# A change to a kernel

A Trainium2 kernel in Tile. Each change is traced through the code before it is run; then its result is given, and at the end why.

## The inputs

From the reference program:

~~~python
D_MODEL = 1024
BATCH = 1
SEQ = 256
DEPTH = 1
MIX_WIDTH = D_MODEL
MLA_WIDTH = MIX_WIDTH // 2
RET_WIDTH = MIX_WIDTH - MLA_WIDTH
MLA_HEADS = 4
MLA_NOPE_DIM = 128
MLA_ROPE_DIM = 64
MLA_QK_DIM = MLA_NOPE_DIM + MLA_ROPE_DIM
MLA_V_DIM = MLA_WIDTH // MLA_HEADS
MLA_Q_RANK = 256
MLA_KV_RANK = 128
Q_BLOCK = 128
RET_HEADS = 4
RET_HEAD_DIM = RET_WIDTH // RET_HEADS
RET_CHUNK = 128
MEM_TOKENS = 256
CROSS_HEADS = 4
CROSS_HEAD_DIM = D_MODEL // CROSS_HEADS
N_GROUPS = 4
EXPERTS_PER_GROUP = 8
N_EXPERTS = N_GROUPS * EXPERTS_PER_GROUP
TOP_K = 2
EXPERT_FF = 256
ROPE_BASE = 10000.0
EPS = 1e-6
NEG_INF = -1e30
IN_SPLITS = (MLA_Q_RANK, MLA_KV_RANK, MLA_ROPE_DIM, RET_WIDTH, RET_WIDTH, RET_WIDTH, RET_WIDTH)
IN_COLS = sum(IN_SPLITS)
DEPTH_2 = 2
HEAD_DIM = 64
FOX_HEADS = 8
FOX_WIDTH = FOX_HEADS * HEAD_DIM
POOL_GROUPS = 4
POOL_WINDOWS = (2, 4, 8, 16)
POOL_WIDTH = D_MODEL - FOX_WIDTH
POOL_GROUP_DIM = POOL_WIDTH // POOL_GROUPS
RWKV_HEADS = D_MODEL // HEAD_DIM
def setup_inputs(seed=0):
    out = dict(first_inputs(seed))
    for name, value in second_inputs(seed + 1).items():
        if name != "x":
            out[name + "_2"] = value
    return out
def setup_inputs(seed=0):
    import zlib
    import numpy as np
    out = dict(_drawn_inputs(seed))
    spreads = {}
    factors = {'mla_q_norm_g': 7.082,
     'mla_kv_norm_g': 8.0,
     'mla_q_qk_g': 8.0,
     'mla_k_qk_g': 8.0,
     'ret_gn_g': 13.815,
     'cross_norm_g': 8.0,
     'mem_norm_g': 4.01,
     'cross_q_qk_g': 4.271,
     'cross_k_qk_g': 4.673,
     'hy_f_bias_2': 21.808,
     'hy_q_gain_2': 118.944,
     'hy_k_gain_2': 123.4,
     'rw_k_k_2': 200.0,
     'rw_ln_b_2': 200.0,
     'moe_norm_g': 8.0,
     'router_b_group': 8.0,
     'router_b_expert': 8.0,
     'ffn_norm_2': 3.246,
     'hy_pool_scale_2': 33.063,
     'rw_w0_2': 3.654,
     'rw_w1_2': 8.0,
     'rw_w2_2': 8.0,
     'rw_a0_2': 2.776,
     'rw_a1_2': 3.354,
     'rw_a2_2': 3.321,
     'rw_k_a_2': 20.662,
     'rw_r_k_2': 2.979,
     'rw_ln_w_2': 44.842}
    for name, (base, spread) in spreads.items():
        noise = np.random.default_rng([zlib.crc32(name.encode()), seed]).standard_normal(out[name].shape)
        drawn = base * np.exp(spread * noise) if base else spread * noise
        out[name] = __import__('jax').numpy.asarray(drawn.astype(out[name].dtype))
    for name, factor in factors.items():
        out[name] = (out[name] * factor).astype(out[name].dtype)
    return out
~~~

## The kernel

This version passes the check below. Parts that the changes do not touch are left out, as marked.

~~~python
import math
from contextlib import ExitStack
import numpy as np
import concourse.bass as bass
import concourse.tile as tile
from concourse import mybir
F32 = mybir.dt.float32
F32R = mybir.dt.float32r
I32 = mybir.dt.int32
AF = mybir.ActivationFunctionType
ALU = mybir.AluOpType
AX = mybir.AxisListType
PSUM = bass.MemoryType.PSUM
P = 128
D = 1024
T = 256
NEG = -1e30
EPS = 1e-6
NRAW = 5
CW = 1024
def make_consts():
    c = {}
# ... lines 23 to 27 left out
    c["invf"] = np.tile(np.concatenate(inv)[None, :], (P, 1)).astype(f32)
# ... lines 29 to 36 left out
    c["iota"] = np.tile(np.concatenate([np.arange(32), 4 - np.arange(4), 8 - np.arange(8)])[None, :], (P, 1)).astype(f32)
# ... lines 38 to 40 left out
    tt = np.arange(T)
# ... lines 42 to 65 left out
class Feat:
    def __init__(self, b, nk, tag, bufs):
        self.h = []
        for k in range(0, nk, 4):
            n = min(4, nk - k)
            self.h.append(
                [
                    b.pp.tile([P, n * T], F32R, tag=f"{tag}{s}", bufs=bufs, name=b.nm(tag)).rearrange("p (k c) -> p k c", k=n)
                    for s in range(2)
                ]
            )
    def k(self, k, lo=0, hi=T):
        return [self.h[k // 4][s][:, k % 4, lo:hi] for s in range(2)]
    def blk(self, k, n, lo=0, hi=T):
        return [self.h[k // 4][s][:, k % 4 : k % 4 + n, lo:hi] for s in range(2)]
class FeatView:
    def __init__(self, f, k0):
        self.f, self.k0 = f, k0
    def k(self, k, lo=0, hi=T):
        return self.f.k(self.k0 + k, lo, hi)
class Block:
    def __init__(self, ctx, tc, I, C, out, dbg=None, phases="ABCDEFG"):
        self.ctx, self.tc, self.nc, self.I, self.C, self.out = ctx, tc, tc.nc, I, C, out
        self.dbg = dbg or {}
        e = ctx.enter_context
        self.cp = e(tc.tile_pool(name="cp", bufs=1))
        self.wp = e(tc.tile_pool(name="wp", bufs=1))
        self.ap = e(tc.tile_pool(name="ap", bufs=1))
        self.small = e(tc.tile_pool(name="small", bufs=1))
        self.pa = e(tc.tile_pool(name="pa", bufs=4, space=PSUM))
        self.pb = e(tc.tile_pool(name="pb", bufs=4, space=PSUM))
# ... lines 97 to 100 left out
        if "A" in phases or "B" in phases:
            with tc.tile_pool(name="pM", bufs=1) as self.pm:
                if "A" in phases:
                    with tc.tile_pool(name="pA", bufs=1) as self.pp:
                        x = self.phase_a(x, "B" in phases)
                    self.dump("xA", x)
                if "B" in phases:
                    with tc.tile_pool(name="pB", bufs=1) as self.pp:
# ... lines 109 to 112 left out
        if "C" in phases:
            with tc.tile_pool(name="pC", bufs=1) as self.pp:
                x = self.phase_c(x)
            self.dump("xC", x)
        for l, (a, b) in enumerate(("DE", "FG")):
            if a in phases:
                with tc.tile_pool(name="p" + a, bufs=1) as self.pp:
                    x = (self.phase_d, self.phase_f)[l](x)
                self.dump("x" + a, x)
            if b in phases:
                with tc.tile_pool(name="p" + b, bufs=1) as self.pp:
                    x = self.ffn(x, l)
                self.dump("x" + b, x)
        if out is not None:
            ov = out[0].rearrange("(t p) d -> p t d", p=P)
            for t in range(2):
                for c in range(2):
                    self.nc.sync.dma_start(ov[:, t, c * 512 : (c + 1) * 512], x[:, t, c * 512 : (c + 1) * 512])
    def nm(self, s="t"):
        self.n += 1
        return f"{s}_{self.n}"
    def t(self, shape, tag, bufs=1, dt=F32):
        pool = self.small if shape[-1] * (shape[1] if len(shape) > 2 else 1) <= 32 else self.pp
        return pool.tile(list(shape), dt, tag=tag, bufs=bufs, name=self.nm(tag))
    def s2(self, n, p=P):
        return self.pp.tile([P, 512], F32, tag="s2", bufs=self.n2, name=self.nm("s2"))[:p, :n]
    def s4(self, n, p=P):
        return self.pp.tile([P, 1024], F32, tag="s4", bufs=self.n4, name=self.nm("s4"))[:p, :n]
    def psa(self, w=512):
        return self.pa.tile([P, 512], F32, tag="acc", name=self.nm("acc"))[:, :w]
    def psb(self, w=512, p=P):
        return self.pb.tile([P, 512], F32, tag="ps", name=self.nm("ps"))[:p, :w]
    def dump(self, name, ap):
        if name in self.dbg:
            self.nc.sync.dma_start(self.dbg[name], ap)
    def dump_tm(self, name, ap, dst=None):
        if name in self.dbg:
            self.nc.sync.dma_start(self.dbg[name].rearrange("(t p) n -> p t n", p=P), ap)
    def mm(self, out, lhsT, rhs, start, stop):
        self.nc.tensor.matmul(out, lhsT, rhs, start=start, stop=stop, skip_group_check=True)
    def mm3(self, out, a, b, start, stop):
        self.mm(out, a[0], b[0], start, False)
        self.mm(out, a[0], b[1], False, False)
        self.mm(out, a[1], b[0], False, stop)
    def tr(self, out, in_):
        k = in_.shape[0]
        self.nc.tensor.transpose(out, in_, self.ident[:k, :k])
    def act(self, out, in_, func=AF.Copy, **kw):
        self.nc.scalar.activation(out, in_, func, **kw)
    def tt(self, out, a, b, op):
        self.nc.vector.tensor_tensor(out, a, b, op)
    def stt(self, out, a, s, b, op0=ALU.mult, op1=ALU.mult):
        self.nc.vector.scalar_tensor_tensor(out, a, s, b, op0, op1)
    def ts(self, out, a, s1, s2=None, op0=ALU.mult, op1=None):
        if op1 is None:
            self.nc.vector.tensor_scalar(out, a, s1, None, op0)
        else:
            self.nc.vector.tensor_scalar(out, a, s1, s2, op0, op1)
    def rstd(self, ssq, scale, eps, bufs=2):
        n = ssq.shape[1]
        v = self.t([P, 16], "rs_v", 4)[:, :n]
        self.ts(v, ssq, scale, eps, ALU.mult, ALU.add)
        r = self.t([P, 16], "rs_r", 6)[:, :n]
        self.nc.gpsimd.tensor_tensor(r, v, self.mhalf[:, :n], ALU.pow)
        return r
    def split(self, src, tag="f", bufs=2):
        shape = list(src.shape)
        n = int(np.prod(shape[1:]))
        a = self.pp.tile([P, n], F32R, tag=tag + "1", bufs=bufs, name=self.nm(tag))
        b = self.pp.tile([P, n], F32R, tag=tag + "2", bufs=bufs, name=self.nm(tag))
        if len(shape) == 3:
            a = a.rearrange("p (a b) -> p a b", a=shape[1])
            b = b.rearrange("p (a b) -> p a b", a=shape[1])
        self.split_to(a, b, src)
        return a, b
    def split_to(self, a, b, src):
        self.nc.scalar.copy(a, src)
        self.tt(b, src, a.bitcast(F32), ALU.subtract)
    def vec_b(self, ap, n, tag="vb", bufs=1):
        v = self.pp.tile([P, n], F32, tag=tag, bufs=bufs, name=self.nm(tag))
        self.nc.gpsimd.dma_start(v, ap.partition_broadcast(P))
        return v
    def wchunk(self, w, k0, nk, c0, ncol):
        r = self.wp.tile([P, CW], F32, tag="w", bufs=NRAW, name=self.nm("w"))
        r = r[:, : nk * ncol].rearrange("p (k c) -> p k c", k=nk)
        self.nc.sync.dma_start(r, w[k0 * P : (k0 + nk) * P, c0 : c0 + ncol].rearrange("(k p) c -> p k c", p=P))
        return r
    def wsplit(self, r):
# ... lines 201 to 203 left out
        for k0 in range(0, nk, step):
            n = min(step, nk - k0)
            w = max(self.sw, ncol)
            ab = [
                self.pp.tile([P, w], F32R, tag=f"w{s}", bufs=self.nw, name=self.nm("ws"))[: r.shape[0], : n * ncol].rearrange("p (k c) -> p k c", k=n)
# ... lines 209 to 212 left out
        return out
    def lin_tm(self, f, w, c0, ncol, nk, evac):
        ps = [self.psa(ncol) for _ in range(2)]
        step = min(nk, CW // ncol)
        for k0 in range(0, nk, step):
            kk = min(step, nk - k0)
            w12 = self.wsplit(self.wchunk(w, k0, kk, c0, ncol))
            for k in range(kk):
                for t in range(2):
                    self.mm3(
                        ps[t],
                        f.k(k0 + k, t * P, (t + 1) * P),
                        w12[k],
                        k0 + k == 0,
                        k0 + k == nk - 1,
                    )
        for t in range(2):
            evac(t, ps[t])
    def consts(self):
        nc = self.nc
        self.k = {}
        for name in ("ident", "causal", "invf"):
            a = self.C[name]
            tl = self.cp.tile(list(a.shape), F32, name="c_" + name)
            nc.scalar.dma_start(tl, a)
            self.k[name] = tl
        self.ident = self.k["ident"]
        self.mhalf = self.cp.tile([P, 16], F32, name="mhalf")
        nc.vector.memset(self.mhalf, -0.5)
    def load_x(self):
        x = self.ap.tile([P, 2, D], F32, tag="x", bufs=1, name=self.nm("x"))
        self.nc.sync.dma_start(x, self.I["x"][0].rearrange("(t p) d -> p t d", p=P))
        return x
    def to_fm(self, src, nk, f, t, k0=0):
        for b in range(0, nk, 4):
            m = min(4, nk - b)
            ps = self.psb(m * P)
            for j in range(m):
                self.tr(ps[:, j * P : (j + 1) * P], src[:, (b + j) * P : (b + j + 1) * P])
            pv = ps.rearrange("p (k c) -> p k c", k=m)
            self.split_to(*f.blk(k0 + b, m, t * P, (t + 1) * P), pv)
    def new_f(self, nk=8, tag="f", bufs=None):
        return Feat(self, nk, tag, bufs or self.nf)
    def norm_fm(self, x, gain, n=D):
        gb = self.vec_b(gain, n)
        f = self.new_f(n // P)
        for t in range(2):
            sq = self.pp.tile([P, D], F32, tag="junk", bufs=1, name=self.nm("junk"))[:, :n]
            ss = self.t([P, 1], "ss", 4)
            self.act(sq, x[t], AF.Square, accum_out=ss)
            r = self.rstd(ss, 1.0 / n, EPS)
            xn = self.s4(n)
            self.stt(xn, x[t], r, gb)
            self.to_fm(xn, n // P, f, t)
        return f
    def ssq_heads(self, src, H, W):
        sq = (self.s2 if H * W <= 512 else self.s4)(H * W).rearrange("p (h w) -> p h w", h=H)
        self.act(sq, src, AF.Square)
        ss = self.t([P, 16], "ssh", 4)[:, :H]
        self.nc.vector.tensor_reduce(ss, sq, AX.X, ALU.add)
        return ss
# ... lines 274 to 284 left out
        kk = self.t([P, 2, n], "angk", 1)
        self.ts(kk, ang, 1.0 / (2 * math.pi))
        magic = 12582912.0
        self.ts(kk, kk, magic, op0=ALU.add)
        self.ts(kk, kk, magic, op0=ALU.subtract)
# ... lines 290 to 299 left out
        self.act(cos, ang, AF.Sin, scale=0.5)
# ... lines 301 to 303 left out
    def rope(self, out, x, t, half, H, off):
        c = self.cos[:, t, off : off + half].unsqueeze(1).broadcast_to([P, H, half])
        s = self.sin[:, t, off : off + half].unsqueeze(1).broadcast_to([P, H, half])
        m = self.s2(H * 2 * half).rearrange("p (h w) -> p h w", h=H)
        x1, x2 = x[:, :, :half], x[:, :, half:]
        self.tt(m[:, :, :half], x2, s, ALU.mult)
        self.tt(m[:, :, half:], x1, s, ALU.mult)
        o = self.s2(H * 2 * half).rearrange("p (h w) -> p h w", h=H)
        self.tt(o[:, :, :half], x1, c, ALU.mult)
        self.tt(o[:, :, half:], x2, c, ALU.mult)
        self.tt(out[:, :, :half], o[:, :, :half], m[:, :, :half], ALU.subtract)
        self.tt(out[:, :, half:], o[:, :, half:], m[:, :, half:], ALU.add)
    def softmax(self, ps, n, H, scale, diag=None):
        if diag is None:
            src = ps
# ... lines 319 to 327 left out
        nm = self.t([P, 8], "nmx", 4)[:, :H]
# ... lines 329 to 338 left out
    def phase_a(self, x, with_memory):
        nc, I = self.nc, self.I
        f = self.norm_fm([x[:, 0, :], x[:, 1, :]], I["attn_norm_g"][0])
        self.rope_tables()
        W = I["w_in"][0]
# ... lines 344 to 353 left out
        for t in range(2):
            ss = self.t([P, 2], "ss", 4)
            sq = self.pp.tile([P, D], F32, tag="junk", bufs=1, name=self.nm("junk"))
# ... lines 357 to 364 left out
        kT = self.t([P, 4, T], "rkT", 1)
        def rope_fm(dst):
            def go(t, ps):
                r = self.s2(512).rearrange("p (h n) -> p h n", h=4)
                self.rope(r, ps.rearrange("p (h w) -> p h w", h=4), t, 64, 4, 32)
                pt = self.psb(512)
                for h in range(4):
                    self.tr(pt[:, h * P : (h + 1) * P], r[:, h, :])
                self.act(dst[:, :, t * P : (t + 1) * P], pt.rearrange("p (h c) -> p h c", h=4))
            return go
# ... lines 375 to 385 left out
    def lin_res(self, f, w, x):
        y = x
        def res(c):
            def go(t, ps):
                self.tt(y[:, t, c * 512 : (c + 1) * 512], ps, x[:, t, c * 512 : (c + 1) * 512], ALU.add)
            return go
        for c in range(2):
            self.lin_tm(f, w, 512 * c, 512, 8, res(c))
        return y
    def mla(self, cb, fc, gq, gk):
        nc, I = self.nc, self.I
# ... lines 397 to 403 left out
        for t in range(2):
            pe = cb[:, t, 384:448]
            sq = self.pp.tile([P, D], F32, tag="junk", bufs=1, name=self.nm("junk"))
# ... lines 407 to 414 left out
        def put(dst, src, w, t, h0, H):
            ts_ = slice(t * P, (t + 1) * P)
            if w == P:
                ps = self.psb(H * P)
                for h in range(H):
                    self.tr(ps[:, h * P : (h + 1) * P], src[:, h, :P])
                self.act(dst[:, h0 : h0 + H, ts_], ps.rearrange("p (h c) -> p h c", h=H))
            else:
                ps = self.psb(P)
                self.tr(ps, src.rearrange("p h w -> p (h w)"))
                self.act(dst[:, h0 // 2, ts_], ps)
        def q_evac(h0):
            def go(t, ps):
                qv = ps.rearrange("p (h w) -> p h w", h=2)
                rq = self.rstd(self.ssq_heads(qv, 2, 192), 1.0 / 192, EPS)
                qn = self.s2(384).rearrange("p (h w) -> p h w", h=2)
                for h in range(2):
                    self.stt(qn[:, h, :], qv[:, h, :], rq[:, h : h + 1], gq)
                qr = self.s2(128).rearrange("p (h w) -> p h w", h=2)
                self.rope(qr, qn[:, :, 128:], t, 32, 2, 0)
                put(qTn, qn, P, t, h0, 2)
                put(qTr, qr, 64, t, h0, 2)
            return go
        def kv_evac(h0):
            def go(t, ps):
                kvv = ps.rearrange("p (h w) -> p h w", h=2)
                ssk = self.ssq_heads(kvv[:, :, :P], 2, P)
                self.act(v[:, h0 : h0 + 2, t, :], kvv[:, :, P:])
                ssk2 = self.t([P, 16], "ssh", 4)[:, :2]
                self.ts(ssk2, ssk, sps[t], op0=ALU.add)
                rk = self.rstd(ssk2, 1.0 / 192, EPS)
                kn = self.s2(256).rearrange("p (h w) -> p h w", h=2)
                for h in range(2):
                    self.stt(kn[:, h, :], kvv[:, h, :P], rk[:, h : h + 1], gk[:, :P])
                kr = self.s2(128).rearrange("p (h w) -> p h w", h=2)
                for h in range(2):
                    self.ts(kr[:, h, :], prs[t][:, 0, :], rk[:, h : h + 1])
                put(kTn, kn, P, t, h0, 2)
                put(kTr, kr, 64, t, h0, 2)
# ... lines 454 to 459 left out
        scale = 192.0 ** -0.5
# ... lines 461 to 488 left out
        return mix
    def retention(self, qT, kT, rv, rg, dm, gg, mix):
        dm = dm.rearrange("p (h c) -> p h c", h=4)
        s0 = self.t([P, 4, T], "pT0", 1)
# ... lines 493 to 498 left out
        ps = self.psb(512)
# ... lines 500 to 514 left out
    def head_norm_fm(self, dst, gain, c):
        def go(t, ps):
            pv = ps.rearrange("p (h w) -> p h w", h=2)
            r = self.rstd(self.ssq_heads(pv, 2, 256), 1.0 / 256, EPS)
            n = self.s2(512)
            for h in range(2):
                self.stt(n[:, h * 256 : (h + 1) * 256], pv[:, h, :], r[:, h : h + 1], gain)
            pt = self.psb(512)
            for j in range(4):
                self.tr(pt[:, j * P : (j + 1) * P], n[:, j * P : (j + 1) * P])
            self.act(dst[:, 4 * c : 4 * c + 4, t * P : (t + 1) * P], pt.rearrange("p (h c) -> p h c", h=4))
        return go
    def memory(self):
        nc, I = self.nc, self.I
# ... lines 529 to 533 left out
        self.ckT = self.pm.tile([P, 8, T], F32, name="ckT")
        self.cv = self.pm.tile([P, 2, D], F32, name="cv")
        W = I["cross_w_kv"][0]
# ... lines 537 to 541 left out
        nc, I = self.nc, self.I
# ... lines 543 to 571 left out
    def phase_c(self, x):
        nc, I = self.nc, self.I
        NB = 9
        ones, strict, iota = (self.pp.tile([P, n], F32, name="c_" + k) for k, n in (("ones", P), ("strict", P), ("iota", 44)))
        for tl, k in ((ones, "ones"), (strict, "strict"), (iota, "iota")):
            nc.gpsimd.dma_start(tl, self.C[k])
        bb = self.pp.tile([P, 36], F32, name="rb")
        nc.gpsimd.dma_start(bb[:, :4], I["router_b_group"][0].partition_broadcast(P))
        nc.gpsimd.dma_start(bb[:, 4:], I["router_b_expert"][0].partition_broadcast(P))
        wr = self.pp.tile([P, 8, 36], F32, name="wr")
# ... lines 582 to 585 left out
        def load(i):
# ... lines 587 to 590 left out
            w = self.pp.tile([P, 4, 512], F32, tag="we", bufs=NB, name=self.nm("we"))
# ... lines 592 to 601 left out
        hm = [self.pp.tile([P, D], F32, name=f"hm{t}") for t in range(2)]
        lg = self.pp.tile([P, 2, 36], F32, name="lg")
        for t in range(2):
            sq = self.pp.tile([P, D], F32, tag="junk", bufs=1, name=self.nm("junk"))
# ... lines 606 to 619 left out
        A, G = self.route(lg, bb, iota)
        pos = self.pp.tile([P, 2, 32], F32, name="pos")
        over = self.pp.tile([P, 2, 32], F32, name="over")
# ... lines 623 to 634 left out
        mx = self.pp.tile([P, 1], F32, name="mxc")
        nc.vector.tensor_reduce(mx, cnt, AX.X, ALU.max)
        mxi = self.pp.tile([P, 1], I32, name="mxi")
        nc.vector.tensor_copy(mxi, mx)
        Pm = [self.pp.tile([P, D], F32, name=f"Pm{t}") for t in range(2)]
        PG = [self.pp.tile([P, D], F32, name=f"PG{t}") for t in range(2)]
# ... lines 641 to 694 left out
    def overflow(self, x, hm, over, wg, wu, wd):
        nc = self.nc
        with self.tc.tile_pool(name="pO", bufs=1) as po:
            hT = po.tile([P, 8, T], F32, name="ohT")
# ... lines 699 to 704 left out
            with self.tc.For_i(0, 32) as e:
                es = bass.ds(e, 1)
                col = po.tile([P, 2], F32, name=self.nm("ocol"))
# ... lines 708 to 710 left out
                for b in range(2):
                    fs = slice(b * P, (b + 1) * P)
                    w = [po.tile([P, 8, P], F32, tag="ow", name=self.nm("ow"), bufs=2) for _ in range(2)]
                    for wt, src in zip(w, (wg, wu)):
                        nc.sync.dma_start(wt, src[es, :, fs].rearrange("e (k p) f -> p (e k) f", p=P))
                    dn = po.tile([P, D], F32, tag="od", name=self.nm("od"))
# ... lines 717 to 721 left out
                    h = po.tile([P, T], F32, tag="oh", name=self.nm("oh"))
# ... lines 723 to 731 left out
    def route(self, lg, bb, iota):
        nc = self.nc
        tl = lambda n, *s: self.pp.tile([P, *s], F32, name=n)
        red = nc.vector.tensor_reduce
        b2 = lambda ap, n: ap.unsqueeze(2).broadcast_to([P, 2, n])
        def first_max(v, n, off, nm_):
            mx, oh = tl(nm_ + "m", 2), tl(nm_ + "o", 2, n)
            red(mx, v, AX.X, ALU.max)
            self.tt(oh, v, b2(mx, n), ALU.is_equal)
            self.tt(oh, oh, iota[:, off : off + n].unsqueeze(1).broadcast_to([P, 2, n]), ALU.mult)
            red(mx, oh, AX.X, ALU.max)
            self.tt(oh, oh, b2(mx, n), ALU.is_equal)
            return oh
        def softmax(v, n, nm_):
            mx, e, sm = tl(nm_ + "x", 2), tl(nm_ + "e", 2, n), tl(nm_ + "s", 2)
            red(mx, v, AX.X, ALU.max)
            self.tt(e, v, b2(mx, n), ALU.subtract)
            self.act(e, e, AF.Exp)
            red(sm, e, AX.X, ALU.add)
            nc.vector.reciprocal(sm, sm)
            self.tt(e, e, b2(sm, n), ALU.mult)
            return e
# ... lines 754 to 788 left out
        A, G = tl("A", 2, 32), tl("G", 2, 32)
        for src, dst in ((o1, A), (w, G)):
# ... lines 791 to 798 left out
    def lin_fm(self, f, w, c0, ncol, nk, evac):
        for j in range(0, ncol, 256):
            ps = self.psb(512)
            for k0 in range(0, nk, 4):
                kk = min(4, nk - k0)
                w12 = self.wsplit(self.wchunk(w, k0, kk, c0 + j, 256))
                self.fm_acc(ps, w12, f, k0, kk, nk)
            evac(j // 256, ps)
    def fm_acc(self, ps, w12, f, k0, kk, nk):
        for k in range(kk):
            for b in range(2):
                self.mm3(
                    ps[:, b * T : (b + 1) * T],
                    [w[:, b * P : (b + 1) * P] for w in w12[k]],
                    f.k(k0 + k),
                    k0 + k == 0 and b == 0,
                    k0 + k == nk - 1,
                )
    def phase_d(self, x):
        nc, I = self.nc, self.I
        I = {k[:-2]: v for k, v in I.items() if k.endswith("_2")}
# ... lines 820 to 834 left out
        W = I["hy_w_in"][0]
        qT = self.t([P, 4, T], "qT", 1)
        kT = self.t([P, 4, T], "kT", 1)
        def head_evac(dst, g):
            def go(t, ps):
                pv = ps.rearrange("p (h w) -> p h w", h=8)
                r = self.rstd(self.ssq_heads(pv, 8, 64), 1.0 / 64, EPS)
                n = self.s2(512)
                nv = n.rearrange("p (h w) -> p h w", h=8)
                self.tt(nv, pv, r.unsqueeze(2).broadcast_to([P, 8, 64]), ALU.mult)
                self.tt(nv, nv, g.unsqueeze(1).broadcast_to([P, 8, 64]), ALU.mult)
                pt = self.psb(512)
                for j in range(4):
                    self.tr(pt[:, j * P : (j + 1) * P], n[:, j * P : (j + 1) * P])
                self.act(dst[:, :, t * P : (t + 1) * P], pt.rearrange("p (h c) -> p h c", h=4))
            return go
        lf = self.t([P, 2, 8], "lf", 1)
        def f_evac(t, ps):
            z = self.t([P, 8], "fz", 2)
            self.tt(z, ps, fb, ALU.add)
            e = self.t([P, 8], "fe", 2)
            self.act(e, z, AF.Abs)
            self.act(e, e, AF.Exp, scale=-1.0)
            self.act(e, e, AF.Ln, bias=1.0)
            self.stt(lf[:, t, :], z, 0.0, e, ALU.min, ALU.subtract)
# ... lines 860 to 867 left out
        sg = self.t([P, 4, T], "sg", 1)
# ... lines 869 to 873 left out
        for t in range(2):
            n = P * (t + 1)
            H = 4 // (t + 1)
# ... lines 877 to 927 left out
    def phase_f(self, x):
        nc = self.nc
        I = {k[3:-2]: v[0] for k, v in self.I.items() if k.startswith("rw_")}
        self.n2, self.n4, self.nf, self.nw, self.sw = 5, 2, 3, 3, 512
        c_ = {}
        for n in ("cum", "gmask", "sel"):
            c_[n] = self.pp.tile(list(self.C[n].shape), F32, name="c_" + n)
            nc.gpsimd.dma_start(c_[n], self.C[n])
        k8 = lambda w=2048: self.pp.tile([P, 2080], F32, tag="k8", bufs=8, name=self.nm("k8"))[:, :w]
        tm = lambda: k8().rearrange("p (t d) -> p t d", t=2)
        k4 = lambda n: self.pp.tile([P, D], F32, tag="k4", bufs=11, name=self.nm(n))
        k32 = lambda n: k4(n).rearrange("p (a b) -> p a b", a=32)
        fmt = lambda: k8().rearrange("p (i c t) -> p i c t", i=8, c=4)
        mr = self.s2(P, 48)
        nc.gpsimd.dma_start(mr, I["mu"].rearrange("i (k p) -> (i k) p", p=P))
        pm = self.psb(48)
        self.tr(pm, mr)
# ... lines 945 to 948 left out
        def columns(names):
            r = self.s2(P, 8 * len(names))
            for n, name in enumerate(names):
                v = I[name] if len(I[name].shape) == 1 else I[name].rearrange("h c -> (h c)")
                nc.gpsimd.dma_start(r[8 * n : 8 * n + 8], v.rearrange("(k p) -> k p", p=P))
            pc = self.psb(8 * len(names))
            self.tr(pc, r)
            o = self.pp.tile([P, 8 * len(names)], F32, name="cols")
            nc.vector.tensor_copy(o, pc)
            return [o[:, 8 * n : 8 * n + 8] for n in range(len(names))]
        a0c, kkc, kac, rkc = columns(("a0", "k_k", "k_a", "r_k"))
        hF = k8(8 * 257).rearrange("p (k c) -> p k c", k=8)
        nc.vector.memset(hF[:, :, 0:1], 0.0)
        gb = self.vec_b(self.I["mix_norm_2"][1], D, "s4", self.n4)
        for t in range(2):
# ... lines 964 to 973 left out
        def mix(i):
            f = self.new_f()
            for b in (0, 4):
                xm = self.s4(D).rearrange("p (k c) -> p k c", k=4)
                for k in range(4):
                    c = i * 8 + b + k
                    self.act(xm[:, k, :], hF[:, b + k, 1:], AF.Copy, scale=mu1[:, c : c + 1])
                    self.stt(xm[:, k, :], hF[:, b + k, :T], mu[:, c : c + 1], xm[:, k, :], ALU.mult, ALU.add)
                self.split_to(*f.blk(b, 4), xm)
            return f
        def rows(ap, n, extra=None):
            r = self.wp.tile([P, CW], F32, tag="w", bufs=NRAW, name=self.nm("w"))
            nc.sync.dma_start(r[:n], ap)
            m = n
            if extra is not None:
                nc.sync.dma_start(r[n : n + 1], extra.unsqueeze(0))
                m = n + 1
            return self.wsplit(r[:m].rearrange("p (k c) -> p k c", k=2))
        def small_split(n, tag="lo", bufs=1):
            return [self.pp.tile([P, T], F32R, tag=f"{tag}{s}", bufs=2 if tag == "lg" else 1, name=self.nm(tag))[:n] for s in range(2)]
        def low_rank(f, w1, func, n):
            ps = self.psb(T, 64)
            w12 = self.wsplit(self.wchunk(w1, 0, 8, 0, 64))
            for k in range(8):
                self.mm3(ps, w12[k], f.k(k), k == 0, k == 7)
            u = self.s2(T, n)
            if n > 64:
                nc.vector.memset(u[64:n], 1.0)
            self.act(u[:64], ps, func)
            us = small_split(n)
            self.split_to(us[0], us[1], u)
            return us
        us = low_rank(mix(1), I["w1"], AF.Tanh, 65)
        ws = rows(I["w2"], 64, I["w0"])
        sg = tm()
        for t in range(2):
            for c in range(2):
                po = self.psb(512)
                self.mm3(po, [q[:, t * P : (t + 1) * P] for q in us], ws[c], True, True)
                self.act(sg[:, t, c * 512 : c * 512 + 512], po, AF.Sigmoid)
        us = low_rank(mix(4), I["a1"], AF.Copy, 64)
        ws = rows(I["a2"], 64)
        av = fmt()
        for i in range(0, 8, 2):
            po = self.psb(512)
            for b in range(2):
                j = i + b
# ... lines 1021 to 1030 left out
        gs_ = []
        for b, n in ((0, P), (1, 32)):
# ... lines 1033 to 1035 left out
            self.split_to(us[0], us[1], u)
            gs_.append(us)
        ep = k8(2080).rearrange("p (i c j) -> p i c j", i=8, c=4)
        em = k8(2080).rearrange("p (i c j) -> p i c j", i=8, c=4)
        for t in range(2):
            for i in range(0, 8, 2):
                pc = self.psb(260)
                for b in range(2):
                    self.mm(pc[:, b * 130 : b * 130 + 130], sg[:, t, (i + b) * P : (i + b + 1) * P], c_["cum"], True, True)
                pv = pc.rearrange("p (b c j) -> p b c j", b=2, c=2)
                for d, sc in ((ep, 1.0), (em, -1.0)):
                    for b in range(2):
                        self.act(d[:, i + b, 2 * t : 2 * t + 2, :], pv[:, b], AF.Exp, scale=sc)
        Dc = self.pp.tile([P, 8, 3], F32, name="Dc")
        self.tt(Dc, ep[:, :, 0:3, 64], em[:, :, 1:4, 0], ALU.mult)
        def fl(ap):
            return ap.rearrange("p i c t -> p (i c) t")
        def p3(ps):
            return ps.rearrange("p (n t) -> p n t", t=64)
        ar = [None, fmt()]
        def r_evac(j, ps):
            sl = slice(2 * j, 2 * j + 2)
            self.tt(fl(ar[1][:, sl]), p3(ps), fl(ep[:, sl, :, 1:65]), ALU.mult)
        self.lin_fm(mix(0), I["w_r"], 0, D, 8, r_evac)
        kkF, kT = fmt(), fmt()
        bT = kkF
        sel = c_["sel"]
        pss = self.psb(T, 16)
        pbo = self.psb(T, 16)
        def k_evac(j, ps):
# ... lines 1066 to 1076 left out
            for b in range(2):
                i = 2 * j + b
                bs = slice(b * T, (b + 1) * T)
                f2 = lambda ap: ap[:, i].rearrange("p c t -> p (c t)")
                self.stt(bo[:, bs], f2(ar[1]), rkc[:, i : i + 1], f2(kT), ALU.mult, ALU.mult)
                self.mm(pbo, sel[:, 16 * i : 16 * i + 16], bo[:, bs], i == 0, i == 7)
        self.lin_fm(mix(2), I["w_k"], 0, D, 8, k_evac)
        ar[0] = fmt()
        selT = self.s4(D, 16)
        nc.gpsimd.dma_start(selT, self.C["selT"])
        nr = self.pp.tile([16, T], F32, name="nr")
        self.act(nr, pss, AF.Sqrt)
        self.ts(nr, nr, 1e-12, op0=ALU.max)
        nc.vector.reciprocal(nr, nr)
        for j in range(4):
            sl = slice(2 * j, 2 * j + 2)
            pn = self.psb(512)
            for b in range(2):
                self.mm(pn[:, b * T : (b + 1) * T], selT[:, (2 * j + b) * P : (2 * j + b + 1) * P], nr, True, True)
            kk = fl(kkF[:, sl])
            self.tt(kk, kk, p3(pn), ALU.mult)
            self.stt(fl(ar[0][:, sl]), kk, -1.0, fl(ep[:, sl, :, 0:64]), ALU.mult, ALU.mult)
            self.tt(kk, kk, fl(av[:, sl]), ALU.mult)
            self.tt(kk, kk, fl(em[:, sl, :, 1:65]), ALU.mult)
        bo16 = self.pp.tile([16, T], F32, name="bo16")
        nc.vector.tensor_copy(bo16, pbo)
        bon = self.pp.tile([P, 2, 16], F32, name="bon")
# ... lines 1104 to 1106 left out
        nc.vector.tensor_copy(bon, pt.rearrange("p (t h) -> p t h", t=2))
        fv = mix(3)
        G = [k8().rearrange("p (h x) -> p h x", h=16) for _ in range(4)]
        Lc = k32("Lc")
        Lo = k32("Lo")
        Ks = lambda q: slice(64 * q, 64 * q + 64)
        Us = lambda q: slice(64 - 64 * q, 128 - 64 * q)
        gm = c_["gmask"]
        for hh in range(2):
            rh = slice(64 * hh, 64 * hh + 64)
            pl = self.psb(512).rearrange("p (n s) -> p n s", n=16)
            for p in range(2):
                for q in range(2):
                    c = 2 * p + q
                    for i0 in (0, 4):
                        ps = self.psb(512).rearrange("p (n x) -> p n x", n=4)
                        for i in range(i0, i0 + 4):
                            for rows_, lhs in ((Us(q), bT), (Ks(q), kT)):
                                for x_ in range(2):
                                    self.mm(ps[rows_, i - i0, 64 * x_ : 64 * x_ + 64], lhs[rh, i, c, :], ar[x_][rh, i, c, :], True, True)
                        u0 = Us(q).start
                        h0 = 2 * i0 + hh
                        for b in range(2):
                            r = slice(u0 + 32 * b, u0 + 32 * b + 32)
# ... lines 1131 to 1133 left out
                    for i in range(8):
                        r = slice(Us(q).start + 32, Us(q).start + 64)
                        self.mm(pl[r, 8 * p + i, :], ar[0][rh, i, c, 32:64], bT[rh, i, c, 0:32], True, True)
            for q in range(2):
                r = slice(Us(q).start + 32, Us(q).start + 64)
                for p in range(2):
                    self.act(Lo[r, 16 * p + hh : 16 * p + 16 : 2, :], pl[r, 8 * p : 8 * p + 8, :])
        BK = [k4("BK") for c in range(3)]
        for c in range(3):
            for i0 in (0, 4):
                ps = self.psb(512)
                for i in range(i0, i0 + 4):
                    for rows_, src in ((Us(c % 2), bT), (Ks(c % 2), kT)):
                        self.mm(ps[rows_, (i - i0) * P : (i - i0 + 1) * P], src[:, i, c, :], self.ident, True, True)
                self.act(BK[c][:, i0 * P : (i0 + 4) * P], ps)
# ... lines 1149 to 1157 left out
        XC = k32("XC")
        YC = k32("YC")
        nc.vector.transpose(XC.rearrange("p n t -> p t n"), Xl)
        nc.vector.transpose(YC.rearrange("p n s -> p s n"), Xl.rearrange("p t s -> p s t"))
        X = k8().rearrange("p (n t) -> p n t", n=32)
        P1 = Ll
        for q in range(2):
            b0 = slice(Us(q).start, Us(q).start + 32)
            b1 = slice(Us(q).start + 32, Us(q).start + 64)
            nc.gpsimd.memset(X[b1, :, 0:32], 0.0)
            self.act(X[b0, :, 0:32], XC[b0])
            self.act(X[b1, :, 32:64], XC[b1])
            for lhs, rk_, rhs, dst in ((Lo, b1, XC, P1[b0]), (YC, b0, P1, X[b0, :, 32:64])):
                for n0 in (0, 16):
                    ps = self.psb(512).rearrange("p (n s) -> p n s", n=16)
                    for n in range(16):
                        self.mm(ps[b0, n, :], lhs[rk_, n0 + n, :], rhs[rk_, n0 + n, :], True, True)
                    nc.vector.tensor_copy(dst[:, n0 : n0 + 16, :], ps[b0])
        UV = [k4("UV") for c in range(4)]
        for c in range(4):
            nc.gpsimd.memset(UV[c][Us(c % 2)], 0.0)
        def v_evac(c):
            def go(t, ps):
                for q in range(2):
                    self.act(UV[2 * t + q][Ks(q), c * 512 : c * 512 + 512], ps[Ks(q)])
            return go
        for c in range(2):
            self.lin_tm(fv, I["w_v"], c * 512, 512, 8, v_evac(c))
        gt = tm()
        gss = [rows(I["g2"][b * P : b * P + n, :], n) for b, n in ((0, P), (1, 32))]
        for t in range(2):
            for c in range(2):
                po = self.psb(512)
                for b in range(2):
                    self.mm3(po, [q[:, t * P : (t + 1) * P] for q in gs_[b]], gss[b][c], b == 0, b == 1)
                self.act(gt[:, t, c * 512 : c * 512 + 512], po)
        Rp = [k4("R") for q in range(2)]
        for q in range(2):
            nc.gpsimd.memset(Rp[q][Ks(q)], 0.0)
        Sc = self.pp.tile([P, 8, 64], F32, name="Sc")
        S = None
        o = self.new_f()
        for p in range(2):
            ys = [self.psa(512) for _ in range(2)]
            for q in range(2):
                c = 2 * p + q
                for hb in range(2):
                    cs = lambda h: slice((h - 8 * hb) * 64, (h - 8 * hb) * 64 + 64)
                    hs_ = lambda h: slice(h * 64, h * 64 + 64)
                    hs = range(8 * hb, 8 * hb + 8)
                    cc = slice(hb * 512, hb * 512 + 512)
                    def with_state(out, x_, last):
                        for i in range(4 * hb, 4 * hb + 4):
                            self.mm(out[:, (i - 4 * hb) * P : (i - 4 * hb + 1) * P], ar[x_][:, i, c, :], S[:, i, :], False, last and i == 4 * hb + 3)
                    pr = self.psb(512)
                    for h in hs:
                        self.mm(pr[Us(q), cs(h)], G[c][:, h, 0:64], UV[c][:, hs_(h)], h == 8 * hb, c == 0)
                    if c:
                        with_state(pr[Us(q)], 0, True)
# ... lines 1217 to 1226 left out
                if c < 3:
# ... lines 1228 to 1236 left out
                    S = k4("S").rearrange("p (i v) -> p i v", i=8)
                    nc.gpsimd.memset(S[0:64, :, 64:128], 0.0)
                    nc.gpsimd.memset(S[64:128, :, 0:64], 0.0)
                    self.act(S[0:64, :, 0:64], Sc[0:64])
                    self.act(S[64:128, :, 64:128], Sc[64:128])
            h8 = lambda ap: ap.rearrange("p (h c) -> p h c", h=8)
            for hb in range(2):
                sl = slice(hb * 512, (hb + 1) * 512)
                lnw = self.vec_b(I["ln_w"][sl], 512, "s2", self.n2)
                lnb = self.vec_b(I["ln_b"][sl], 512, "s2", self.n2)
                z = self.group_norm(ys[hb], 8, 64, 64e-5)
                self.tt(z, z, lnw, ALU.mult)
# ... lines 1249 to 1263 left out
    def ffn(self, x, l):
        nc, I = self.nc, self.I
        wg, wu, wd = (I[f"ffn_w_{n}_2"][l] for n in ("gate", "up", "down"))
        f = self.norm_fm([x[:, 0, :], x[:, 1, :]], I["ffn_norm_2"][l])
        F = wg.shape[1]
# ... lines 1269 to 1295 left out
        return x
    def group_norm(self, ps, H, W, eps):
        nc = self.nc
        st = self.t([P, 8, 6], "gst", 2)[:, :H, :]
        mv = self.t([P, 8, 2], "gmv", 2)[:, :H, :]
        for h in range(H):
            nc.vector.bn_stats(st[:, h, :], ps[:, h * W : (h + 1) * W])
        for h in range(H):
            nc.vector.bn_aggr(mv[:, h, :], st[:, h, :])
        r = self.rstd(mv[:, :, 1], 1.0, eps)
        y = self.s2(512)
        for h in range(H):
            sl = slice(h * W, (h + 1) * W)
            self.ts(y[:, sl], ps[:, sl], mv[:, h, 0:1], r[:, h : h + 1], ALU.subtract, ALU.mult)
        return y
_INS = """x mem positions attn_norm_g w_in mla_q_norm_g mla_w_uq mla_kv_norm_g mla_w_ukv mla_q_qk_g mla_k_qk_g
# ... lines 1312 to 1316 left out
def kernel(**inputs):
# ... lines 1318 to 1320 left out
    arrays, I, C = {}, {}, {}
    for name in _INS:
        a = np.ascontiguousarray(inputs[name])
        arrays[f"in_{name}_dram"] = a
        I[name] = nc.dram_tensor(f"in_{name}_dram", a.shape, mybir.dt.from_np(a.dtype), kind="ExternalInput").ap()
    for name, a in make_consts().items():
        arrays[f"c_{name}_dram"] = a
        C[name] = nc.dram_tensor(f"c_{name}_dram", a.shape, mybir.dt.from_np(a.dtype), kind="ExternalInput").ap()
    out = nc.dram_tensor("out_0_dram", (1, T, D), F32, kind="ExternalOutput").ap()
# ... lines 1330 to 1335 left out
~~~

## The check

Each version is built for the chip and then run in the instruction-level simulator with its race detector on. The run must end, and the outputs must be finite and agree with the reference within bounds. A version can fail by a data race, a semaphore race, a deadlock, NaN or inf, wrong values, a read of memory that it has not written, or a refusal by the build. The simulator fills memory that was never written with NaN and refuses most reads of bytes that still belong to an earlier tile. Tile gives a tile its slot at its first write; tiles of one tag take their slots in the order in which the code first writes them, while other ready work may be reordered; a deadlock over slots is found when the kernel is built. The race detector takes semaphore waits and drains, with what follows from them, as order. Queue order serves between TensorE's matmuls and transposes, except in the row-tile case below; on another engine it does not order a compute instruction's write after an earlier compute instruction's read, whatever the distance. It also counts as data races, when nothing orders them, two engines on one PSUM bank and 32-partition quadrant, reads included; two matmuls from different row tiles of one tiling mode into one bank and quadrant; and two Pool instructions in which different Q7 cores both read or both write the same 16 partitions, the cores being counted from each operand's start partition. A wait on an engine's compute instruction covers its earlier compute instructions. Most reads of SBUF or PSUM bytes last written under another tensor's name are refused, padding included.

## Change 1, to the kernel above

~~~diff
--- before.py
+++ after.py
@@ -933,7 +933,7 @@
         for n in ("cum", "gmask", "sel"):
             c_[n] = self.pp.tile(list(self.C[n].shape), F32, name="c_" + n)
             nc.gpsimd.dma_start(c_[n], self.C[n])
-        k8 = lambda w=2048: self.pp.tile([P, 2080], F32, tag="k8", bufs=8, name=self.nm("k8"))[:, :w]
+        k8 = lambda w=2048: self.pp.tile([P, 2080], F32, tag="k8", bufs=6, name=self.nm("k8"))[:, :w]
         tm = lambda: k8().rearrange("p (t d) -> p t d", t=2)
         k4 = lambda n: self.pp.tile([P, D], F32, tag="k4", bufs=11, name=self.nm(n))
         k32 = lambda n: k4(n).rearrange("p (a b) -> p a b", a=32)
@@ -1044,18 +1044,18 @@
                     self.mm(pc[:, b * 130 : b * 130 + 130], sg[:, t, (i + b) * P : (i + b + 1) * P], c_["cum"], True, True)
                 pv = pc.rearrange("p (b c j) -> p b c j", b=2, c=2)
                 for d, sc in ((ep, 1.0), (em, -1.0)):
-                    for b in range(2):
-                        self.act(d[:, i + b, 2 * t : 2 * t + 2, :], pv[:, b], AF.Exp, scale=sc)
+                    self.act(d[:, i : i + 2, 2 * t : 2 * t + 2, :], pv, AF.Exp, scale=sc)
         Dc = self.pp.tile([P, 8, 3], F32, name="Dc")
         self.tt(Dc, ep[:, :, 0:3, 64], em[:, :, 1:4, 0], ALU.mult)
         def fl(ap):
             return ap.rearrange("p i c t -> p (i c) t")
         def p3(ps):
             return ps.rearrange("p (n t) -> p n t", t=64)
-        ar = [None, fmt()]
+        ar = self.pp.tile([P, 4096], F32, name="ar").rearrange("p (i c x t) -> p i c x t", i=8, c=4, x=2)
+        arx = lambda x_, sl: ar[:, sl, :, x_, :].rearrange("p i c t -> p (i c) t")
         def r_evac(j, ps):
             sl = slice(2 * j, 2 * j + 2)
-            self.tt(fl(ar[1][:, sl]), p3(ps), fl(ep[:, sl, :, 1:65]), ALU.mult)
+            self.tt(arx(1, sl), p3(ps), fl(ep[:, sl, :, 1:65]), ALU.mult)
         self.lin_fm(mix(0), I["w_r"], 0, D, 8, r_evac)
         kkF, kT = fmt(), fmt()
         bT = kkF
@@ -1077,11 +1077,9 @@
             for b in range(2):
                 i = 2 * j + b
                 bs = slice(b * T, (b + 1) * T)
-                f2 = lambda ap: ap[:, i].rearrange("p c t -> p (c t)")
-                self.stt(bo[:, bs], f2(ar[1]), rkc[:, i : i + 1], f2(kT), ALU.mult, ALU.mult)
+                self.stt(p3(bo[:, bs]), ar[:, i, :, 1, :], rkc[:, i : i + 1], kT[:, i], ALU.mult, ALU.mult)
                 self.mm(pbo, sel[:, 16 * i : 16 * i + 16], bo[:, bs], i == 0, i == 7)
         self.lin_fm(mix(2), I["w_k"], 0, D, 8, k_evac)
-        ar[0] = fmt()
         selT = self.s4(D, 16)
         nc.gpsimd.dma_start(selT, self.C["selT"])
         nr = self.pp.tile([16, T], F32, name="nr")
@@ -1095,7 +1093,7 @@
                 self.mm(pn[:, b * T : (b + 1) * T], selT[:, (2 * j + b) * P : (2 * j + b + 1) * P], nr, True, True)
             kk = fl(kkF[:, sl])
             self.tt(kk, kk, p3(pn), ALU.mult)
-            self.stt(fl(ar[0][:, sl]), kk, -1.0, fl(ep[:, sl, :, 0:64]), ALU.mult, ALU.mult)
+            self.stt(arx(0, sl), kk, -1.0, fl(ep[:, sl, :, 0:64]), ALU.mult, ALU.mult)
             self.tt(kk, kk, fl(av[:, sl]), ALU.mult)
             self.tt(kk, kk, fl(em[:, sl, :, 1:65]), ALU.mult)
         bo16 = self.pp.tile([16, T], F32, name="bo16")
@@ -1122,8 +1120,7 @@
                         ps = self.psb(512).rearrange("p (n x) -> p n x", n=4)
                         for i in range(i0, i0 + 4):
                             for rows_, lhs in ((Us(q), bT), (Ks(q), kT)):
-                                for x_ in range(2):
-                                    self.mm(ps[rows_, i - i0, 64 * x_ : 64 * x_ + 64], lhs[rh, i, c, :], ar[x_][rh, i, c, :], True, True)
+                                self.mm(ps[rows_, i - i0, :], lhs[rh, i, c, :], ar[rh, i, c, :, :].rearrange("p x t -> p (x t)"), True, True)
                         u0 = Us(q).start
                         h0 = 2 * i0 + hh
                         for b in range(2):
@@ -1133,19 +1130,21 @@
                         self.tt(G[c][:, h0 : h0 + 7 : 2, :], ps, m, ALU.mult)
                     for i in range(8):
                         r = slice(Us(q).start + 32, Us(q).start + 64)
-                        self.mm(pl[r, 8 * p + i, :], ar[0][rh, i, c, 32:64], bT[rh, i, c, 0:32], True, True)
+                        self.mm(pl[r, 8 * p + i, :], ar[rh, i, c, 0, 32:64], bT[rh, i, c, 0:32], True, True)
             for q in range(2):
                 r = slice(Us(q).start + 32, Us(q).start + 64)
                 for p in range(2):
                     self.act(Lo[r, 16 * p + hh : 16 * p + 16 : 2, :], pl[r, 8 * p : 8 * p + 8, :])
-        BK = [k4("BK") for c in range(3)]
-        for c in range(3):
-            for i0 in (0, 4):
-                ps = self.psb(512)
-                for i in range(i0, i0 + 4):
-                    for rows_, src in ((Us(c % 2), bT), (Ks(c % 2), kT)):
-                        self.mm(ps[rows_, (i - i0) * P : (i - i0 + 1) * P], src[:, i, c, :], self.ident, True, True)
-                self.act(BK[c][:, i0 * P : (i0 + 4) * P], ps)
+        UV = [k4("UV") for c in range(4)]
+        for c in range(4):
+            nc.gpsimd.memset(UV[c][Us(c % 2)], 0.0)
+        def v_evac(c):
+            def go(t, ps):
+                for q in range(2):
+                    self.act(UV[2 * t + q][Ks(q), c * 512 : c * 512 + 512], ps[Ks(q)])
+            return go
+        for c in range(2):
+            self.lin_tm(fv, I["w_v"], c * 512, 512, 8, v_evac(c))
         Ll = k32("Ll")
         nc.vector.transpose(Ll, Lc.rearrange("p n t -> p t n"))
         Xl = k32("Xl")
@@ -1173,32 +1172,24 @@
                     for n in range(16):
                         self.mm(ps[b0, n, :], lhs[rk_, n0 + n, :], rhs[rk_, n0 + n, :], True, True)
                     nc.vector.tensor_copy(dst[:, n0 : n0 + 16, :], ps[b0])
-        UV = [k4("UV") for c in range(4)]
-        for c in range(4):
-            nc.gpsimd.memset(UV[c][Us(c % 2)], 0.0)
-        def v_evac(c):
-            def go(t, ps):
-                for q in range(2):
-                    self.act(UV[2 * t + q][Ks(q), c * 512 : c * 512 + 512], ps[Ks(q)])
-            return go
-        for c in range(2):
-            self.lin_tm(fv, I["w_v"], c * 512, 512, 8, v_evac(c))
-        gt = tm()
-        gss = [rows(I["g2"][b * P : b * P + n, :], n) for b, n in ((0, P), (1, 32))]
-        for t in range(2):
-            for c in range(2):
-                po = self.psb(512)
-                for b in range(2):
-                    self.mm3(po, [q[:, t * P : (t + 1) * P] for q in gs_[b]], gss[b][c], b == 0, b == 1)
-                self.act(gt[:, t, c * 512 : c * 512 + 512], po)
+        BK = [k4("BK") for c in range(3)]
+        for c in range(3):
+            for i0 in (0, 4):
+                ps = self.psb(512)
+                for i in range(i0, i0 + 4):
+                    for rows_, src in ((Us(c % 2), bT), (Ks(c % 2), kT)):
+                        self.mm(ps[rows_, (i - i0) * P : (i - i0 + 1) * P], src[:, i, c, :], self.ident, True, True)
+                self.act(BK[c][:, i0 * P : (i0 + 4) * P], ps)
         Rp = [k4("R") for q in range(2)]
         for q in range(2):
             nc.gpsimd.memset(Rp[q][Ks(q)], 0.0)
         Sc = self.pp.tile([P, 8, 64], F32, name="Sc")
         S = None
         o = self.new_f()
+        yss = []
         for p in range(2):
             ys = [self.psa(512) for _ in range(2)]
+            yss.append(ys)
             for q in range(2):
                 c = 2 * p + q
                 for hb in range(2):
@@ -1208,7 +1199,7 @@
                     cc = slice(hb * 512, hb * 512 + 512)
                     def with_state(out, x_, last):
                         for i in range(4 * hb, 4 * hb + 4):
-                            self.mm(out[:, (i - 4 * hb) * P : (i - 4 * hb + 1) * P], ar[x_][:, i, c, :], S[:, i, :], False, last and i == 4 * hb + 3)
+                            self.mm(out[:, (i - 4 * hb) * P : (i - 4 * hb + 1) * P], ar[:, i, c, x_, :], S[:, i, :], False, last and i == 4 * hb + 3)
                     pr = self.psb(512)
                     for h in hs:
                         self.mm(pr[Us(q), cs(h)], G[c][:, h, 0:64], UV[c][:, hs_(h)], h == 8 * hb, c == 0)
@@ -1239,12 +1230,21 @@
                     nc.gpsimd.memset(S[64:128, :, 0:64], 0.0)
                     self.act(S[0:64, :, 0:64], Sc[0:64])
                     self.act(S[64:128, :, 64:128], Sc[64:128])
-            h8 = lambda ap: ap.rearrange("p (h c) -> p h c", h=8)
+        gt = tm()
+        gss = [rows(I["g2"][b * P : b * P + n, :], n) for b, n in ((0, P), (1, 32))]
+        for t in range(2):
+            for c in range(2):
+                po = self.psb(512)
+                for b in range(2):
+                    self.mm3(po, [q[:, t * P : (t + 1) * P] for q in gs_[b]], gss[b][c], b == 0, b == 1)
+                self.act(gt[:, t, c * 512 : c * 512 + 512], po)
+        h8 = lambda ap: ap.rearrange("p (h c) -> p h c", h=8)
+        for p in range(2):
             for hb in range(2):
                 sl = slice(hb * 512, (hb + 1) * 512)
                 lnw = self.vec_b(I["ln_w"][sl], 512, "s2", self.n2)
                 lnb = self.vec_b(I["ln_b"][sl], 512, "s2", self.n2)
-                z = self.group_norm(ys[hb], 8, 64, 64e-5)
+                z = self.group_norm(yss[p][hb], 8, 64, 64e-5)
                 self.tt(z, z, lnw, ALU.mult)
                 self.tt(z, z, lnb, ALU.add)
                 bv = self.s2(512)
~~~

### Trace

1. Hunks, in order.
 - (a) Tag `k8` goes from `bufs=8` to `bufs=6`.
 - (b) Exp evacuation: one call over two `i` values, PSUM `pv` into `ep`/`em`.
 - (c) `ar` becomes one `[P, 4096]` tile in its own tag; `arx` views it and `r_evac` writes half x=1.
 - (d) The `k_evac` product reads `ar[:, i, :, 1, :]`; the `ar[0] = fmt()` allocation goes.
 - (e) The kk loop writes half x=0.
 - (f) The G matmuls are merged over x, and the `pl` matmul indexes the new `ar`.
 - (g) `BK` leaves its place before `Ll`; `UV` and the `w_v` projection (tags `k4`, `acc`, `w`) take that place.
 - (h) `BK` now follows the `X` solve; the `gt` block leaves.
 - (i) `yss` collects the four `acc` tiles.
 - (j) `with_state` indexes the new `ar`.
 - (k) `gt`, then the group-norm loop, come after the whole state loop.

2. Hunk b. `d[:, i : i + 2, 2 * t : 2 * t + 2, :]` is [128, 2, 2, 65], and `pv` is `(b c j)` with b=2, c=2, j=65, the same shape. The first trip i=0, t=0 fills i 0..1, c 0..1; the last, i=6, t=1, fills i 6..7, c 2..3. The union is all 8 by 4 cells. ScalarE may read PSUM and write SBUF, and three free dims remain, so this closes.

3. Hunks c, d, e. In `ar` the strides are i 512, c 128, x 64, t 1. Merging `(i c)` is legal since 4*128 = 512. `arx(1, sl)` is [128, 8, 64], as is `p3(ps)` for 512 columns. In `k_evac`, `p3(bo[:, bs])` is [128, 4, 64], matching `ar[:, i, :, 1, :]` and `kT[:, i]`. x=1 is written for j=0..3 by `r_evac` before those reads; x=0 is written for j=0..3 before the G matmuls. Every byte of `ar` has a writer under its own name.

4. Hunk f. `ar[rh, i, c, :, :]` has x and t adjacent, giving 128 contiguous columns into `ps[rows_, i - i0, :]`, which is 128 wide. Column 64*x_ + t is where the two old matmuls put it. `start=True` on each clears written-bits over the bank and quadrants, but nothing there accumulates, and the Trainium skill's PSUM page says only bits are cleared, not data. The values are the same.

5. Space. `k8` loses 2 * 2080 * 4 = 16640 bytes and `ar` adds 4096 * 4 = 16384, so the net is -256 bytes per partition. No space refusal arises from this.

6. Hunk a, count of `k8`. First writes in code order are `hF`, `sg`, `av`, `ep`, `em`, `kkF`/`kT`, `G[0..3]`, `X`, `gt`. Part of `k_evac` is left out; any further `k8` tile there could only add pressure.
 - `hF`, `sg`, `av`, `ep`, `em` take five slots, and the first of `kkF`/`kT` takes the sixth.
 - The other takes the slot of `sg`, whose last readers are the `cum` matmuls before it.
 - The four `G` tiles need four releases: `hF` (last read in `mix(3)`, which precedes G), `av`, `ep` and `em` (last printed reads in the kk loop). These come earlier in the code, so the G tiles get slots.
 
 Live after the G loop: `kkF` (= `bT`), `kT`, `G[0]`, `G[1]`, `G[2]`, `G[3]`. That is six of six.

7. Next in the tag is `X`, first written by `nc.gpsimd.memset(X[b1, :, 0:32], 0.0)` or another of its writes. Which release can it have? `G[c]` is read by `self.mm(pr[Us(q), cs(h)], G[c][:, h, 0:64], ...)` in the state loop, after `BK`. `bT` and `kT` are read by the `BK` matmuls `self.mm(ps[rows_, ...], src[:, i, c, :], self.ident, ...)`, which hunk h put after the whole `X` solve. In the old code `BK` stood before `X`, and eight slots then released `kkF` and `kT` in time. Now every holder of a slot has a reader later in the code than X's first write.

8. Can reordering save it, with BK's work issued while X waits? BK's inputs are ready, so this needs its `ps` tiles. `self.pb` has `bufs=4`, tag `ps`, and tiles of one tag are first written in code order. The solve loop makes eight `ps` tiles ahead of BK's first one:
 - q=0: tiles 1, 2 (lhs `Lo`, evacuated to `P1[b0]`) need nothing of X and are released. Tiles 3, 4 (lhs `YC`) are evacuated only by `nc.vector.tensor_copy(dst..., ps[b0])` with dst = `X[b0, :, 32:64]`, so they hold their slots until X has one.
 - q=1: tiles 5, 6 go to `P1` rows 0..31 and are released. Tiles 7, 8 again wait for X.
 
 Tiles 3, 4, 7, 8 hold 4 of 4 banks. BK's first tile is the ninth, so it cannot be written until one of them is copied into X.

9. The cycle: X waits for a `k8` slot; the nearest releases (`bT`, `kT`) wait for the BK matmuls; those wait for a `ps` slot; that waits for a copy into X. The G exit is no way out: its `pr` tile comes after BK's in tag `ps`. Hidden lines 1217-1236 are also after this and cannot release earlier. `psa` is another tag and does not help.

10. Remaining places, briefly.
 - `k4`, 11 slots: `Lc`, `Lo`, four `UV`, `Ll`, `Xl`, `XC`, `YC` make ten; `BK[0]` is the eleventh, and the next two can use `Lc` and `Xl`, both last read by transposes. No second deadlock shows there.
 - `acc`: the four `ys` tiles fit 4 slots, since the `w_v` projection evacuates its own first.
 - `gt` after the state loop would find X or G released. Lines 1249-1263 are left out, so their reads are not judged.
 - `with_state` takes 64 contiguous columns per `i`, as before.

11. Weighing: layout and indexing changes close. The `k8` shortage combined with BK moved behind X holds under every schedule, because both tags hand out slots in code order and all four `ps` banks fill. It would be met at build time, before any value could go wrong. The forecast is a deadlock over slots.

Verdict before the run: it deadlocks (chance of passing: 4 in 100).

### Result

The version deadlocked.

~~~text
DeadlockException: Deadlock detected!
Tile k8_1664_8283 (needed by I-8284, InstMemset from kernel.py::1166) is waiting for a slot of tag 'k8' of pool 'pF' (bufs=6); all of that tag's slots are held by k8_1479_7272, k8_1480_7273, k8_1557_7713, k8_1558_7714, k8_1559_7715, k8_1560_7716.
Tile w_1789_9196 (needed by I-9197, InstDMACopy from kernel.py::198) is waiting for a slot of tag 'w' of pool 'wp' (bufs=5); all of that tag's slots are held by w_1720_8864, w_1767_9104, w_1772_9126, w_1777_9148, w_1782_9170.
Tile ws_1723_8870 (needed by I-8872, InstTensorCopy from kernel.py::189) is waiting for a slot of tag 'w1' of pool 'pF' (bufs=3); all of that tag's slots are held by ws_1716_8856, ws_1718_8860, ws_1721_8866.
Tile ps_1676_8437 (needed by I-8438, InstMatmult from kernel.py::152) is waiting for a slot of tag 'ps' of pool 'pb' (bufs=4); all of that tag's slots are held by ps_1667_8323, ps_1668_8341, ps_1671_8398, ps_1672_8416.
If the tiles on a line above must be live at the same time, raise bufs= for their tag or give some of them another tag.
  line 1330, in kernel: with tile.TileContext(nc) as tc:
~~~

## Trying a fix

Steps 7 to 9 found it: `k8_1664_8283` is X, refused at line 1166 while bT, kT and four G tiles hold `k8`. BK's `ps_1676_8437` stands behind four held solve banks. BK must precede X, yet follow YC, since before `Ll` it would starve YC in `k4`.

~~~diff
--- before.py
+++ after.py
@@ -1159,4 +1159,12 @@
         nc.vector.transpose(XC.rearrange("p n t -> p t n"), Xl)
         nc.vector.transpose(YC.rearrange("p n s -> p s n"), Xl.rearrange("p t s -> p s t"))
+        BK = [k4("BK") for c in range(3)]
+        for c in range(3):
+            for i0 in (0, 4):
+                ps = self.psb(512)
+                for i in range(i0, i0 + 4):
+                    for rows_, src in ((Us(c % 2), bT), (Ks(c % 2), kT)):
+                        self.mm(ps[rows_, (i - i0) * P : (i - i0 + 1) * P], src[:, i, c, :], self.ident, True, True)
+                self.act(BK[c][:, i0 * P : (i0 + 4) * P], ps)
         X = k8().rearrange("p (n t) -> p n t", n=32)
         P1 = Ll
@@ -1173,12 +1181,4 @@
                         self.mm(ps[b0, n, :], lhs[rk_, n0 + n, :], rhs[rk_, n0 + n, :], True, True)
                     nc.vector.tensor_copy(dst[:, n0 : n0 + 16, :], ps[b0])
-        BK = [k4("BK") for c in range(3)]
-        for c in range(3):
-            for i0 in (0, 4):
-                ps = self.psb(512)
-                for i in range(i0, i0 + 4):
-                    for rows_, src in ((Us(c % 2), bT), (Ks(c % 2), kT)):
-                        self.mm(ps[rows_, (i - i0) * P : (i - i0 + 1) * P], src[:, i, c, :], self.ident, True, True)
-                self.act(BK[c][:, i0 * P : (i0 + 4) * P], ps)
         Rp = [k4("R") for q in range(2)]
         for q in range(2):
~~~

BK's six `ps` tiles now precede the solve and release bT and kT, which serve X and later gt. In `k4`, ten tiles precede BK[0], the eleventh; BK[1] and BK[2] take the slots of Lc and Xl after the transposes. R and S likely use what the solve frees. No space is added. The main risk is a left-out reader of Lc or Xl, or a later fault in the lines left out of the state loop and group norm. Chance of passing: 84 in 100.

The patched version passed the check.

The pass, in the simulator and not on a chip, bears out that with `BK` ahead of `X` six `k8` buffers suffice. The patch cures the fault, but gives up hunk h's placing of `BK` after the solve. "BK must precede X" is too strong: with six buffers it is enough that `BK`'s `ps` tiles come before the solve's tiles fill all four banks, and with `bufs=7` X would take the seventh slot. Neither was run, and the space for a seventh slot was not checked. That `BK` "would starve YC" before `Ll` was not run. The uses of freed `k4` slots partly rest on left-out lines.

## Why change 1 failed

The rule that decides is the check's own: tiles of one tag get their slots at their first writes, in code order, so a later tile of a tag cannot take its slot ahead of earlier ones. Here two tags wait on each other, `k8` for `X` and `ps` for `BK`. In the earlier passing kernel `BK` stood before `X`, so `bT` and `kT` could be released first.

On a chip. The build stops while the instructions are being ordered, so no program exists and nothing reaches a chip.

The trace in hindsight. The forecast was right. Steps 6 to 9 decided it: six `k8` holders, and "Tiles 3, 4, 7, 8 hold 4 of 4 banks". Counted from `ps_1665`, these are the four holders that the message names, and "the ninth" is the blocked first `BK` tile, `ps_1676`, since the three `k4` tiles of `BK` take the numbers 1673 to 1675. Step 5's -256 bytes recounts correctly (16384 - 16640).

Step 10 rests partly on left-out lines, for the last reads of `Lc` and `Xl` and for "`gt` after the state loop would find X or G released". The message names no `k4` or `acc` tile, and the patched version, with the same two tags at 11 and 4 buffers, built and passed. Step 6's doubt about further `k8` tiles in the hidden part of `k_evac` is settled for this point: the six holders are the expected ones, so no such tile holds a slot when `X` waits.

To carry over. When a change lowers `bufs`, or moves the last reader of a slot's holder behind the next tile of that tag, list the holders at that tile's first write. Then count whether some holder's last reader can still get the slots of other tags that it needs, in code order, while the new tile waits.
